# A change to a kernel

A Trainium2 kernel in raw Bass. Each change is traced through the code before it is run; then its result is given, and at the end why.

## The inputs

From the reference program:

~~~python
D_MODEL = 1024
BATCH = 1
SEQ = 256
DEPTH = 2
N_EVEN = (DEPTH + 1) // 2
N_ODD = DEPTH // 2
RMS_EPS = 1e-6
SSM_GROUP = 16
SSM_GROUPS = D_MODEL // SSM_GROUP
SSM_STATE = 64
SSM_CHUNK = 128
DT_MIN = 1e-3
DT_MAX = 1e-1
MLA_HEADS = 16
MLA_NOPE = 64
MLA_ROPE = 32
MLA_V = 64
MLA_QK = MLA_NOPE + MLA_ROPE
MLA_Q_RANK = 384
MLA_KV_RANK = 256
ROPE_THETA = 10000.0
Q_BLOCK = 128
FFN_DIM = 2816
N_EXPERTS = 8
TOP_K = 2
EXPERT_DIM = 1792
kernel_name = 'hybrid_s5_mla_moe_sandwich_adaln'
~~~

The reference program's inputs, by name, type and shape:

~~~text
x: float32 [1, 256, 1024]
c: float32 [1, 1024]
positions: int32 [1, 256]
norm_g: float32 [2, 4, 1024]
w_ada: float32 [2, 1024, 6144]
b_ada: float32 [2, 6144]
ssm_a_re: float32 [1, 64, 64]
ssm_a_im: float32 [1, 64, 64]
ssm_log_dt: float32 [1, 64]
ssm_b_re: float32 [1, 64, 64, 16]
ssm_b_im: float32 [1, 64, 64, 16]
ssm_c_re: float32 [1, 64, 16, 64]
ssm_c_im: float32 [1, 64, 16, 64]
ssm_d: float32 [1, 1024]
ssm_w_glu: float32 [1, 1024, 2048]
ffn_w_in: float32 [1, 1024, 5632]
ffn_w_out: float32 [1, 2816, 1024]
mla_w_in: float32 [1, 1024, 672]
mla_q_norm: float32 [1, 384]
mla_kv_norm: float32 [1, 256]
mla_w_uq: float32 [1, 384, 1536]
mla_w_ukv: float32 [1, 256, 2048]
mla_w_o: float32 [1, 1024, 1024]
moe_w_router: float32 [1, 1024, 8]
moe_b_router: float32 [1, 8]
moe_w_in: float32 [1, 8, 1024, 3584]
moe_w_out: float32 [1, 8, 1792, 1024]
~~~

## The kernel

This version passes the check below. Parts that the changes do not touch are left out, as marked.

~~~python
import math
from contextlib import ExitStack
import numpy as np
import concourse.bass as bass
from concourse import mybir
F32, F32R, I32, U32 = mybir.dt.float32, mybir.dt.float32r, mybir.dt.int32, mybir.dt.uint32
ALU, ACT, AX = mybir.AluOpType, mybir.ActivationFunctionType, mybir.AxisListType
P = 128
D = 1024
DT = D // P
SEQ = 256
TT = SEQ // P
EPS = 1e-6
# ... lines 14 to 21 stand in the diff
QK = NOPE + ROPE
QR, KR = 384, 256
PROJ = QR + KR + ROPE
HALF = ROPE // 2
SCALE = QK ** -0.5
NEG = -1e30
RING = 6
# ... lines 29 to 32 left out
TWO_PI_2 = float(np.float32(round((2 * math.pi - TWO_PI_1) * 2 ** 21) / 2 ** 21))
TWO_PI_3 = float(np.float32(2 * math.pi - TWO_PI_1 - TWO_PI_2))
INV_2PI = float(np.float32(1 / (2 * math.pi)))
# ... lines 36 to 39 left out
def raw_stream():
# ... lines 41 to 43 left out
    ada = list(range(24, 48))
# ... lines 45 to 73 left out
def program(nc, x_in, c_in, pos_in, norm_g, w_ada, b_ada, a_re, a_im, log_dt, b_re, b_im, c_re, c_im, d_in,
# ... lines 75 to 77 left out
    with ctx:
        KB = 1024
        BASE = 16512
        def at(name, shape, kb, dtype=F32):
            return nc.alloc_sbuf_tensor_at(name, shape, dtype, offset=BASE + int(kb * KB))
# ... lines 83 to 85 left out
            return nc.dram_tensor(name, shape, F32, kind="Internal").ap()
        RAW = at("raw", [P, RING, UNIT], 0)
        HI = at("w_hi", [P, RING, UNIT], 48, F32R)
        LO = at("w_lo", [P, RING, UNIT], 96, F32R)
        O = at("s5_out_map", [P, 2, GI, L + 1, GH], 48)
# ... lines 91 to 114 stand in the diff
        AROWS = at("a_rows", [96, 2, NS], 139.5)
        LDT = at("ldt_rows", [96, 2], 140)
        AT = at("a_t", [P, 96], 140.5)
        X = at("x", [P, TT, D], 144)
        TOK = at("tok", [P, TT, D], 152)
# ... lines 120 to 122 left out
        JUNK = at("junk", [P, 2, D], 176)
        JUNK0 = at("junk0", [P, 2, D], 188)
# ... lines 125 to 132 left out
        MROW = at("mod_rows", [4, 2, 256], 198)
# ... lines 134 to 144 left out
        PB = at("probs", [P, 2, 384], 196)
# ... lines 146 to 153 left out
        YACC = at("y_acc", [P, TT, D], 184)
# ... lines 155 to 173 left out
        IDENT = at("ident", [P, P], kc)
        VEC = at("vec_t", [P, 88], kc + .5)
        MOD = at("mod_t", [P, NSEC, DT], kc + .875)
        CS = at("rope_cs", [P, 2, TT, HALF], kc + 1.25)
        ST = at("stats", [P, 32], kc + 1.5)
# ... lines 179 to 183 left out
        PS = ctx.enter_context(nc.psum_tensor("ps", [P, 8, 512], F32))
# ... lines 185 to 196 left out
        EPSC = at("eps_c", [P, 1], kc + 3.125 + .1875)
        WSL = at("slot_w", [P, 1], kc + 3.125 + .28125)
        CNT = nc.alloc_sbuf_tensor_at("expert_counts", [P, 16], I32, offset=BASE + int((kc + 3.125 + .3125) * KB))
        INVF = at("inv_freq", [P, HALF], kc + 3.125 + .21875)
        scr_u = scratch("scr_u", [D, L, NJ])
        scr_y = scratch("scr_y", [D, L, NJ])
        scr_gate = scratch("scr_gate", [4, D])
        scr_x = scratch("scr_x", [SEQ, D])
        raw_in = [sem(f"raw_in{i}") for i in range(RING)]
# ... lines 206 to 208 left out
        def sems(text):
            return [sem(n) for n in text.split()]
        ada_used, hi_done, lo_done, unit_used = sems("ada_used hi_done lo_done unit_used")
        at_ok, ident_ok, iota_ok, rows_in, a_in, bn_in, cn_in, x_ld, pos_ld = sems(
            "at_ok ident_ok iota_ok rows_in a_in bn_in cn_in x_ld pos_ld")
        vec_ps, vec_ok, ldt_ok, at_ps, ct_ps, ct_ok, cact_ok, cb_ok = sems(
# ... lines 215 to 226 stand in the diff
        x_out, p_sb, p_rt, p_nrm, p_ps, p_f32, p_hi, p_lo = sems(
            "x_out p_sb p_rt p_nrm p_ps p_f32 p_hi p_lo")
        cs_arg, cs_ok, q_sb, q_rope, k_rope, kf_ok, vv_ok = sems(
            "cs_arg cs_ok q_sb q_rope k_rope kf_ok vv_ok")
        qk_ps, qk_sb, s_mm, s_max, e_ok, pn_ok, pt_ps, pt_sb, o_mm, o_hi, o_lo = sems(
            "qk_ps qk_sb s_mm s_max e_ok pn_ok pt_ps pt_sb o_mm o_hi o_lo")
        rc_in, tri_ok, lgt_mm, lgt_sb, lg_ps, td_ok, te_ok, msk_ok, pos_ps, hot_ok, ovf_ok = sems(
            "rc_in tri_ok lgt_mm lgt_sb lg_ps td_ok te_ok msk_ok pos_ps hot_ok ovf_ok")
        g_mm, g_f32, g_hi, g_lo, e_silu, e_prod, t_ps, t_hi, t_lo, pt1_ps, pt1_sb, ysb_ok, sc_mm, acc_ok = sems(
            "g_mm g_f32 g_hi g_lo e_silu e_prod t_ps t_hi t_lo pt1_ps pt1_sb ysb_ok sc_mm acc_ok")
        v_in = [sem(f"v_in{i}") for i in range(2)]
        v_used, v_hot, v_gps, v_x, v_gu, v_silu, v_prod, v_tps, v_t, v_y, v_sc, v_acc = sems(
            "v_used v_hot v_gps v_x v_gu v_silu v_prod v_tps v_t v_y v_sc v_acc")
        out_done = sem("out_done")
        def most_crowded(eng):
            eng.wait_ge(ovf_ok, 1)
# ... lines 243 to 252 left out
        def link(eng, s, box, ins):
            box[0] += 1
            ins.then_inc(s, 1)
            eng.wait_ge(s, box[0])
        block = ctx.enter_context(nc.Block())
        def wait_raw(eng, r):
            eng.wait_ge(raw_in[r % RING], RAW_COUNT[r])
        def step_piece(kind, s, w_in2, w_out2):
            if kind == "C":
                return "p (k n) -> p k n", dict(k=2), w_out2[s * FB:(s + 1) * FB, :].rearrange("(k p) n -> p k n", p=P)
            half = "AB".index(kind)
            src = w_in2.rearrange("(k p) (g n) -> p k g n", p=P, g=2)
# ... lines 265 to 301 left out
        def wait_raw_moe(eng, i, m):
            if isinstance(i, int):
                return wait_raw(eng, RAW_OF_W[moe_at(i, m)])
            r = RAW_OF_W[moe_at(1, m)]
            grows = RAW_COUNT[r + 6 * MSTEPS] - RAW_COUNT[r]
            eng.wait_ge(raw_in[r % RING], i * grows + (RAW_COUNT[r] - grows))
        def moe_loop(eng, pair):
            pair(0, True, False)
# ... lines 310 to 340 stand in the diff
            for src in (norm_g.rearrange("l i (t p) -> (l i t) p", p=P), d_in.rearrange("(t p) -> t p", p=P),
                        c_in.rearrange("a (t p) -> (a t) p", p=P), q_norm.rearrange("(t p) -> t p", p=P),
                        kv_norm.rearrange("(t p) -> t p", p=P)):
# ... lines 344 to 349 stand in the diff
                dst = dst.rearrange(form, **dims) if dims else dst
                for g in range(dims.get("g", 1)):
                    part = (dst[:, :, g, :], src[:, :, g, :]) if "g" in dims else (dst, src)
                    sp.dma_start(*part).then_inc(raw_in[slot], 16)
            looped = 6 * MSTEPS - 1
            for r, (kind, n) in enumerate(STREAM[:RAW_OF_W[V_MOE + looped]]):
                if r == RAW_OF_W[RING]:
                    sp.wait_ge(y2_ok, 4)
                    for tau in range(1, L, 2):
# ... lines 359 to 369 stand in the diff
                    src = w_ada[s // 6, 2 * kk * P:2 * (kk + 1) * P, (s % 6) * D:(s % 6 + 1) * D]
                    sp.dma_start(RAW[:, slot, :].rearrange("p (k n) -> p k n", k=2),
                                 src.rearrange("(k p) n -> p k n", p=P)).then_inc(raw_in[slot], 16)
                else:
                    load(slot, n)
            with sp.Fori(1, NE // 2) as i:
                for m in range(-1, looped):
                    sp.wait_ge(lo_done, moe_at(i, m - RING + 1))
                    slot = (RAW_OF_W[V_MOE] + m) % RING
                    tau, q = divmod(m + 1, 3)
                    j, s = divmod(tau - q // 2, MSTEPS)
                    if q < 2:
                        src = moe_in[bass.ds(i * 2 + j, 1), :, :].rearrange("o (k p) (g n) -> p (o k) g n", p=P, g=2)
                        dst = RAW[:, slot, :].rearrange("p (k g n) -> p k g n", k=4, g=2)
                        for g in range(2):
                            sp.dma_start(dst[:, :, g, :], src[:, 4 * q:4 * q + 4, g, s * FB:(s + 1) * FB])\
                                .then_inc(raw_in[slot], 16)
                    else:
                        src = moe_out[bass.ds(i * 2 + j, 1), s * FB:(s + 1) * FB, :].rearrange("o (k p) n -> p (o k) n", p=P)
                        sp.dma_start(RAW[:, slot, :].rearrange("p (k n) -> p k n", k=2), src).then_inc(raw_in[slot], 16)
            sp.wait_ge(lo_done, V_ALL - RING)
            load(RAW_OF_W[V_ALL - 1] % RING, V_ALL - 1)
            def pass_weights(e, k):
                w_e = moe_in[bass.ds(e, 1), :, :].rearrange("o (k p) (g n) -> p (o k) g n", p=P, g=2)
                wo_e = moe_out[bass.ds(e, 1), :, :].rearrange("o (s k p) n -> s p (o k) n", k=2, p=P)
                for s in range(MSTEPS):
                    if s == 0:
                        sp.wait_ge(v_hot, k * 3 + 1)
                    elif s >= 2:
                        sp.wait_ge(v_used, k * MSTEPS + s - 1)
# ... lines 400 to 402 left out
                    sp.dma_start(VDN[:, s % 2, :, :], wo_e[s, :, :, :]).then_inc(v_in[s % 2], 16)
            most = most_crowded(sp)
            sp.wait_ge(lo_done, V_ALL)
            second_passes(sp, most, pass_weights)
        def wait_section_free(eng, s):
            if s in GATES:
                eng.wait_ge(gate_out[GATES.index(s)], 16)
            else:
                eng.wait_ge(mod_ok, sum(1 for i in range(s + 1) if i not in GATES))
        @block.gpsimd
        def _(pool):
            chain = [0]
            def link_(ins):
                link(pool, pch, chain, ins)
# ... lines 417 to 419 left out
            for g2 in range(2):
                for c, b in enumerate((b_re, b_im)):
                    pool.dma_start(BN[g2 * NS:(g2 + 1) * NS, c, :, :],
                                   b[g2 * GI:(g2 + 1) * GI, :, :].rearrange("g p h -> p g h")).then_inc(bn_in, 16)
# ... lines 424 to 429 left out
            pool.memset(EPSC[:, :], EPS).then_inc(iota_ok, 1)
            def section_rows(s):
# ... lines 432 to 434 left out
                pool.dma_start(BROW[:, s % 2, :], b_ada[l, kind * D:(kind + 1) * D].rearrange("(c n) -> c n", c=4))\
                    .then_inc(bias_in[s % 2], 16)
                pool.dma_start(NROW[:, s % 2, :], norm_g[l, 1 if kind == 2 else 3, :].rearrange("(c n) -> c n", c=4))\
                    .then_inc(bias_in[s % 2], 16)
            def gate_store(s):
                pool.wait_ge(mrow_ok, s + 1)
                pool.dma_start(scr_gate[GATES.index(s), :].rearrange("(c n) -> c n", c=4), MROW[:, s % 2, :])\
# ... lines 442 to 458 stand in the diff
            section_rows(5)
            gate_store(5)
            pool.wait_ge(yt_ok, DT)
            pool.wait_ge(gate_out[0], 16)
            pool.dma_start(GROW[:, :], scr_gate[0, :].partition_broadcast(P)).then_inc(gate_in, 16)
            section_rows(6)
            pool.wait_ge(res_ok, TT)
# ... lines 466 to 487 left out
        def _(pe):
            mm, tr = nc.tensor.matmul, nc.tensor.transpose
# ... lines 490 to 500 left out
            tr(PS[:, 2, 0:85], ROWS[0:85, :], IDENT[0:85, 0:85]).then_inc(vec_ps, 1)
            pe.wait_ge(a_in, 48)
            pe.wait_ge(ldt_ok, 1)
            tr(PS[:, 3, 0:96], AROWS[:, :, :].rearrange("a g p -> a (g p)"), IDENT[0:96, 0:96]).then_inc(at_ps, 1)
# ... lines 505 to 511 left out
            def ada(n):
                s, kk = divmod(n, 4)
                wait_raw(pe, RAW_OF_ADA[n])
                if n == 0:
                    pe.wait_ge(cb_ok, 1)
                if kk == 0 and s >= 2 and s not in (6, 7):
                    old = s - 2
                    pe.wait_ge(wide_ok, old + 1)
                    if old not in GATES:
                        pe.wait_ge(mod_ok, sum(1 for i in range(old + 1) if i not in GATES))
                for k in range(2):
                    for c4 in range(4):
                        last = mm(PS[32 * c4:32 * c4 + 32, ada_bank(s), 0:256], CB[:, 2 * kk + k, :],
                                  RAW[:, RAW_OF_ADA[n] % RING, k * D + c4 * 256:k * D + (c4 + 1) * 256],
                                  start=kk == 0 and k == 0, stop=kk == 3 and k == 1)
                last.then_inc(ada_used, 1)
            def mod_columns(s):
                pe.wait_ge(mrow_ok, s + 1)
                for half in range(2):
                    last = mm(PS[:, ada_bank(s), 256 + half:256 + half + 7:2], MROW[0:4, s % 2, half * P:(half + 1) * P],
                              IDENT[0:4, 0:4], start=True, stop=True)
                last.then_inc(mod_ps, 1)
            def r_round(r):
                for c in range(2):
                    n = 2 * r + c
                    pe.wait_ge(rblk_ok, n + 1)
                    if n >= 2:
                        pe.wait_ge(rt_ok, n - 1)
                    for q in range(4):
                        last = tr(PS[:, 6 + c, q * P:(q + 1) * P],
                                  RBLK[:, c, q, :, :].rearrange("p t h -> p (t h)"), IDENT[:, :])
                    last.then_inc(rt_ps, 1)
            def norm(m, src):
                pe.wait_ge(n_tok, TT * (m + 1))
                for r in range(4):
                    if r >= 2:
                        pe.wait_ge(n_f32, DT * m + 2 * (r - 1))
                    for dt in (2 * r, 2 * r + 1):
                        for tt in range(TT):
# ... lines 551 to 612 stand in the diff
                for half in range(2):
                    v = V_GLU + 2 * n + half
                    wait_unit(v)
                    w = unit(v, "p (k n) -> p k n", k=4)
                    for tt in range(TT):
                        for k in range(4):
                            kt = 4 * half + k
                            if n == 0 and tt == 0:
                                pe.wait_ge(zl_ok, kt + 1)
# ... lines 622 to 625 left out
                        elif half == 1:
# ... lines 627 to 667 left out
            pe.wait_ge(res_ok, 2 * TT)
# ... lines 669 to 734 left out
            def head_values(h):
# ... lines 736 to 739 left out
                dst = PS[b * VD:(b + 1) * VD, 6 + pair % 2, 0:SEQ]
# ... lines 741 to 840 left out
            def expert_pair(i, first, last_pair):
                for tau in range(2 * MSTEPS):
# ... lines 843 to 848 left out
                    for half, m in enumerate((a, b)):
                        pe.wait_ge(lo_done, moe_at(i, m) + 1)
                        if s == 0:
                            pe.wait_ge(g_lo, e * 2 + half + 1)
# ... lines 853 to 911 left out
        def _(act):
            chain = [0]
            def link_(ins):
                link(act, ach, chain, ins)
            af, cp = nc.scalar.activation, ACT.Copy
            done = [0]
            def split_to(v_end):
                while done[0] < v_end:
                    v = done[0]
                    slot, w = v % RING, unit_width(v)
                    wait_raw(act, RAW_OF_W[v])
                    if v >= RING:
                        act.wait_ge(unit_used, v - RING + 1)
                    af(HI[:, slot, 0:w], RAW[:, RAW_OF_W[v] % RING, 0:w], cp).then_inc(hi_done, 1)
                    done[0] += 1
            act.dma_start(LDT[64:96, :], log_dt.rearrange("(x g) -> g x", x=2),
                          allow_slow_non_contiguous=True).then_inc(a_in, 16)
            for i, a in enumerate((a_re, a_im)):
                act.dma_start(AROWS[32 * i:32 * i + 32, :, :], a.rearrange("(x g) p -> g x p", x=2)).then_inc(a_in, 16)
            for c, cc in enumerate((c_re, c_im)):
# ... lines 932 to 938 stand in the diff
            af(SM[:, 18, :], SM[:, 1, :], ACT.Exp)
            af(SM[:, 19, :], SM[:, 1, :], ACT.Tanh, scale=0.5)
            af(SM[:, 20, :], SM[:, 1, :], ACT.Exp, scale=float(L)).then_inc(fun_ok, 1)
            act.wait_ge(vec_ok, 1)
# ... lines 943 to 948 stand in the diff
            def wide(s):
                act.wait_ge(ada_used, 4 * (s + 1))
                if s >= 2:
                    act.wait_ge(row_in[s % 2], 16 * (s // 2))
                af(WIDE[:, s % 2, :], PS[:, (4 if s < 6 else 6) + s % 2, 0:256], cp).then_inc(wide_ok, 1)
                act.wait_ge(wide_ok, s + 1)
                if s >= 2:
                    wait_section_free(act, s - 2)
                act.dma_start(MROW[:, s % 2, :], WIDE[0:P:32, s % 2, :]).then_inc(row_in[s % 2], 16)
            def rt_copy(n):
# ... lines 959 to 1004 stand in the diff
                              Y2[GH * tau:GH * (tau + 1), :, :, :].rearrange("p a c j -> p (a c) j")).then_inc(y_out, 16)
            act.dma_start(X[:, :, :], x_in[0].rearrange("(t p) n -> p t n", p=P)).then_inc(x_ld, 16)
            split_to(2)
            act.wait_ge(y_out, 16 * L)
            act.dma_start(YT[:, :, :, :], scr_y.rearrange("(a p) t j -> p a t j", p=P)).then_inc(yt_in, 16)
            split_to(4)
            for dt in range(DT):
                act.wait_ge(yt_ok, dt + 1)
                link_(af(H32[:, dt, :].rearrange("p (j t) -> p t j", t=L), YT[:, dt, :, :], ACT.Gelu_apprx_tanh))
                af(AH[:, dt, :], H32[:, dt, :], cp).then_inc(zh_ok, 1)
# ... lines 1015 to 1025 left out
            def residual_stats(n, pieces):
# ... lines 1027 to 1030 left out
                af(ST[:, 16:18], ST[:, 14:16], ACT.Sqrt, bias=EPSC[:, :], scale=1.0 / D).then_inc(r_rt, 1)
# ... lines 1032 to 1037 left out
            for t in range(FSTEPS):
                va = V_FFN + 3 * t - (1 if t else 0)
                for ft in range(2):
# ... lines 1041 to 1051 left out
                    af(GTH[:, f % 4, :], FP[:, f % 4, :], cp).then_inc(f_hi, 1)
# ... lines 1053 to 1075 left out
            af(ST[:, 6:8], ST[:, 2:4], ACT.Sqrt, bias=EPSC[:, :], scale=1.0 / KR).then_inc(p_rt, 1)
            for i in range(5):
                act.wait_ge(p_f32, i + 1)
                af(CQH[:, i, :], C32[:, i, :], cp).then_inc(p_hi, 1)
# ... lines 1080 to 1090 left out
            for b in range(4):
                kv = PS[:, (6 + b) % 8, :].rearrange("p (h d) -> p h d", h=4)
                af(KF[:, 0, 4 * b:4 * b + 4, 0:NOPE], kv[:, :, 0:NOPE], cp).then_inc(kf_ok, 1)
                af(VV[:, 0, 4 * b:4 * b + 4, :], kv[:, :, NOPE:], cp).then_inc(vv_ok, 1)
            split_to(V_MLA + 12)
            for i in range(H + 3):
# ... lines 1097 to 1102 left out
                if 0 <= h < H:
                    b = h % 2
                    act.wait_ge(s_max, h + 1)
                    for tt in range(TT):
                        pr = PB[:, b, 0:P] if tt == 0 else PB[:, b, P:]
                        last = af(pr, pr, ACT.Exp, bias=ST[:, 4 + 2 * b + tt:5 + 2 * b + tt], scale=SCALE,
                                  accum_out=ST[:, 8 + 2 * b + tt:9 + 2 * b + tt])
# ... lines 1110 to 1130 left out
            def gather_columns(e, b, r, first=False):
# ... lines 1132 to 1134 left out
                for q in range(4):
                    scale, shift = MOD[:, 10, 4 * r + q:4 * r + q + 1], MOD[:, 9, 4 * r + q:4 * r + q + 1]
# ... lines 1137 to 1141 left out
            def weighted_rows(e, b, first, last_expert):
# ... lines 1143 to 1147 left out
                af(YSB[:, :], PS[:, 2 * b:2 * b + 2, :].rearrange("p a n -> p (a n)"), cp,
                   scale=WSL[:, 0:1]).then_inc(ysb_ok, 1)
# ... lines 1150 to 1212 left out
            act.wait_ge(u_out, 16 * DT)
            act.wait_ge(y_out, 16 * L)
# ... lines 1215 to 1218 left out
        def _(dve):
            chain = [0]
            v_ = nc.vector
            def link_(ins):
                link(dve, dch, chain, ins)
            tt_, ts_, stt = v_.tensor_tensor, v_.tensor_scalar, v_.scalar_tensor_tensor
# ... lines 1225 to 1233 left out
            def cmul(out, x, y, t):
# ... lines 1235 to 1239 left out
                ins = tt_(out[1], out[1], t[1], ALU.add)
# ... lines 1241 to 1254 left out
            v_.tensor_copy(AROWS[64:96, :, :], LDT[64:96, :].unsqueeze(2).broadcast_to([32, 2, NS])).then_inc(ldt_ok, 1)
# ... lines 1256 to 1265 left out
            dve.wait_ge(dt_ok, 1)
            tt_(sm(1), are, sm(0), ALU.mult).then_inc(tre_ok, 1)
# ... lines 1268 to 1272 left out
            reduce_angle(sm(6, 2), sm(11, 2), sm(26, 2), 0.25).then_inc(ang_ok, 1)
            dve.wait_ge(cact_ok, 1)
            v_.tensor_copy(CB[:, :, :], ST[:, 24:32].unsqueeze(2).broadcast_to([P, DT, 32])).then_inc(cb_ok, 1)
            dve.wait_ge(fun_ok, 2)
# ... lines 1277 to 1290 left out
            tt_(sm(27), sm(27), sm(28), ALU.add)
            link_(tt_(sm(29), sm(29), sm(30), ALU.subtract))
            tt_(sm(31), sm(27), sm(24), ALU.mult)
            link_(tt_(sm(32), sm(29), sm(24), ALU.mult))
            tb = [RTMP[:, i, :].rearrange("p (g h) -> p g h", g=GI) for i in range(2)]
            dve.wait_ge(bn_in, 64)
            fb = [sm(31 + i).unsqueeze(2).broadcast_to([P, GI, GH]) for i in range(2)]
            link_(cmul([BB[:, c, :, :] for c in range(2)], fb, [BN[:, c, :, :] for c in range(2)], tb))
            def pw(t0, t1):
                return [PW[:, c, :, t0:t1] for c in range(2)]
            def tmp(n):
                return [RTMP[:, i, 0:GI * n].rearrange("p (g n) -> p g n", g=GI) for i in range(2)]
            link_(cmul(pw(2, 3), pw(1, 2), pw(1, 2), tmp(1)))
# ... lines 1304 to 1310 stand in the diff
            dve.wait_ge(bb_ok, 1)
            def r_block(r):
                g = slice(4 * r, 4 * r + 4)
                if r:
                    dve.wait_ge(rt_ps, 2 * r)
                sh = [P, 4, L, GH]
                p = [PWR[:, c, g, :].unsqueeze(3).broadcast_to(sh) for c in range(2)]
                b = [BB[:, c, g, :].unsqueeze(2).broadcast_to(sh) for c in range(2)]
                o = [RBLK[:, c, :, :, :] for c in range(2)]
                t = [RTMP[:, i, :].rearrange("p (g t h) -> p g t h", g=4, t=L) for i in range(2)]
                tt_(o[0], p[0], b[0], ALU.mult)
                tt_(t[0], p[1], b[1], ALU.mult)
                tt_(o[1], p[0], b[1], ALU.mult)
                link_(tt_(t[1], p[1], b[0], ALU.mult))
                tt_(o[0], o[0], t[0], ALU.subtract).then_inc(rblk_ok, 1)
                tt_(o[1], o[1], t[1], ALU.add).then_inc(rblk_ok, 1)
            def mod_rows(s):
                dve.wait_ge(row_in[s % 2], 16 * (s // 2 + 1))
                dve.wait_ge(bias_in[s % 2], 32 * (s // 2 + 1))
                rows = MROW[:, s % 2, :]
                if s in GATES:
                    link_(tt_(rows, rows, BROW[:, s % 2, :], ALU.add))
                    tt_(rows, rows, NROW[:, s % 2, :], ALU.mult).then_inc(mrow_ok, 1)
                else:
                    tt_(rows, rows, BROW[:, s % 2, :], ALU.add).then_inc(mrow_ok, 1)
            def mod_columns(s):
                bank = (4 if s < 6 else 6) + s % 2
                n = sum(1 for i in range(s + 1) if i not in GATES)
                dve.wait_ge(mod_ps, n)
                src = PS[:, bank, 256:256 + DT]
                l, kind = divmod(s, 6)
                if kind in (1, 4):
                    w = VEC[:, (4 * l + (0 if kind == 1 else 2)) * DT:(4 * l + (0 if kind == 1 else 2) + 1) * DT]
                    stt(out=MOD[:, s, :], in0=src, scalar=1.0, in1=w, op0=ALU.add, op1=ALU.mult).then_inc(mod_ok, 1)
                else:
                    v_.tensor_copy(MOD[:, s, :], src).then_inc(mod_ok, 1)
            def norm_rows(m, src, dst):
                dve.wait_ge(n_rt, m + 1)
                link_(v_.reciprocal(ST[:, 8:10], ST[:, 6:8]))
                for tt in range(TT):
                    ts_(dst[:, tt, :], src[:, tt, :], ST[:, 8 + tt:9 + tt], None, ALU.mult).then_inc(n_tok, 1)
# ... lines 1352 to 1354 left out
            def norm_columns(m, split=True):
                dve.wait_ge(mod_ok, 2 * (m + 1))
                for dt in range(DT):
                    dve.wait_ge(n_ps, 4 * m + dt // 2 + 1)
                    a, b = columns(m, dt)
                    ts_(H32[:, dt, :], PS[:, 6 + (dt // 2) % 2, (dt % 2) * SEQ:(dt % 2 + 1) * SEQ], a, b, ALU.mult, ALU.add)\
# ... lines 1361 to 1363 left out
                if split:
                    norm_lo(m, DT - 2)
                    norm_lo(m, DT - 1)
            def norm_lo(m, dt):
# ... lines 1368 to 1380 stand in the diff
            mod_columns(1)
            dve.wait_ge(mod_ok, 2)
            for dt in range(DT):
                dve.wait_ge(n_ps, dt // 2 + 1)
# ... lines 1385 to 1396 stand in the diff
            m = 1
            while m < NJ:
                y = [a.unsqueeze(2).broadcast_to([P, GI, m]) for a in z]
                link_(cmul([TAB[:, c, :, m:2 * m] for c in range(2)], [TAB[:, c, :, 0:m] for c in range(2)], y, tmp(m)))
                if 2 * m < NJ:
                    t1, t2 = sm(27), sm(28)
                    tt_(t1, z[0], z[0], ALU.mult)
                    tt_(t2, z[1], z[1], ALU.mult)
                    link_(tt_(nz[1], z[0], z[1], ALU.mult))
                    tt_(nz[0], t1, t2, ALU.subtract)
# ... lines 1407 to 1436 stand in the diff
            tt_(S[:, 0, :, 1:], g0, cos, ALU.mult)
            link_(tt_(t, g1, sin, ALU.mult))
            tt_(S[:, 1, :, 1:], g1, cos, ALU.mult)
            link_(tt_(S[:, 0, :, 1:], S[:, 0, :, 1:], t, ALU.subtract))
            link_(tt_(t, g0, sin, ALU.mult))
            tt_(S[:, 1, :, 1:], S[:, 1, :, 1:], t, ALU.add).then_inc(s_ok, 1)
            mod_rows(4)
            mod_columns(4)
            mod_rows(5)
            split_to(2)
            dve.wait_ge(yt_in, 16)
            for dt in range(DT):
                stt(out=YT[:, dt, :, :], in0=UT[:, dt, :, :], scalar=VEC[:, 64 + dt:65 + dt], in1=YT[:, dt, :, :],
                    op0=ALU.mult, op1=ALU.add).then_inc(yt_ok, 1)
            for dt in range(DT):
                dve.wait_ge(zh_ok, dt + 1)
                tt_(AL[:, dt, :], H32[:, dt, :], AH[:, dt, :].bitcast(F32), ALU.subtract).then_inc(zl_ok, 1)
# ... lines 1454 to 1461 left out
            def residual(n, pieces):
                dve.wait_ge(r_ss, n + 1)
                tt_(ST[:, 14:16], ST[:, 10:14:2], ST[:, 11:14:2], ALU.add).then_inc(r_sum, 1)
# ... lines 1465 to 1471 left out
                for i in range(4):
                    x = X[:, i // 2, (i % 2) * 512:(i % 2 + 1) * 512]
                    last = tt_(x, x, RES[:, i, :], ALU.add)
                    if i % 2:
                        last.then_inc(res_ok, 1)
            dve.wait_ge(x_ld, 32)
# ... lines 1478 to 1480 left out
            for t in range(FSTEPS):
                va = V_FFN + 3 * t - (1 if t else 0)
                for ft in range(2):
# ... lines 1484 to 1492 left out
                    tt_(GTL[:, f % 4, :], FP[:, f % 4, :], GTH[:, f % 4, :].bitcast(F32), ALU.subtract).then_inc(f_lo, 1)
# ... lines 1494 to 1505 left out
            dve.wait_ge(iota_ok, 1)
# ... lines 1507 to 1514 left out
            for tt in range(TT):
                q, kv = PR[:, tt, 0:QR], PR[:, tt, QR:QR + KR]
                ts_(q, q, ST[:, 8 + tt:9 + tt], None, ALU.mult)
                ts_(kv, kv, ST[:, 10 + tt:11 + tt], None, ALU.mult).then_inc(p_nrm, 1)
# ... lines 1519 to 1522 left out
            for i in range(5):
                dve.wait_ge(p_hi, i + 1)
                tt_(CQL[:, i, :], C32[:, i, :], CQH[:, i, :].bitcast(F32), ALU.subtract).then_inc(p_lo, 1)
# ... lines 1526 to 1528 left out
            def rotate(dst, src, tt, n):
                sh = [P, n, HALF]
                cos, sin = [CS[:, i, tt, :].unsqueeze(1).broadcast_to(sh) for i in range(2)]
# ... lines 1532 to 1560 left out
            for i in range(H + 3):
# ... lines 1562 to 1569 left out
                if 0 <= h < H:
# ... lines 1571 to 1574 left out
                    for tt in range(TT):
                        c0, c1 = (0, P) if tt == 0 else (P, 3 * P)
                        last = v_.tensor_tensor_reduce(
                            out=PB[:, b, c0:c1], in0=PS[:, 2 + b, c0:c1], in1=MASK[:, P if tt == 0 else 0:],
                            scale=1.0, scalar=3 * NEG, op0=ALU.add, op1=ALU.max, accum_out=ST[:, 12 + 2 * b + tt:13 + 2 * b + tt])
# ... lines 1580 to 1640 left out
            def add_piece(e, i, first, bank=7):
                tt, dh = divmod(i, 2)
                dst = YACC[:, tt, dh * 512:(dh + 1) * 512]
# ... lines 1644 to 1694 left out
            def second_pass(e, k):
# ... lines 1696 to 1720 left out
                for i in range(4):
                    dst = YACC[:, i // 2, (i % 2) * 512:(i % 2 + 1) * 512]
# ... lines 1723 to 1746 left out
~~~

## The check

Each version is built for the chip and then run in the instruction-level simulator with its race detector on. The run must end, and the outputs must be finite and agree with the reference within bounds. A version can fail by a data race, a semaphore race, a deadlock, NaN or inf, wrong values, a read of memory that it has not written, or a refusal by the build. The simulator fills memory that was never written with NaN and refuses most reads of bytes that still belong to an earlier tile. The race detector takes semaphore waits and drains, with what follows from them, as order. Queue order serves between TensorE's matmuls and transposes, except in the row-tile case below; on another engine it does not order a compute instruction's write after an earlier compute instruction's read, whatever the distance. It also counts as data races, when nothing orders them, two engines on one PSUM bank and 32-partition quadrant, reads included; two matmuls from different row tiles of one tiling mode into one bank and quadrant; and two Pool instructions in which different Q7 cores both read or both write the same 16 partitions, the cores being counted from each operand's start partition. A wait on an engine's compute instruction covers its earlier compute instructions. Most reads of SBUF or PSUM bytes last written under another tensor's name are refused, padding included.

## Change 1, to the kernel above

~~~diff
--- before.py
+++ after.py
@@ -14,8 +14,7 @@
 NG, GH, NS, L = 64, 16, 64, 8
 NJ = SEQ // L
 GI = NG // 2
-O_ON_POOL = 6
-Y_ORDER = (0, 2, 1, 3)
+STRIP_ORDER = (0, 2, 1, 3)
 FFN, NE, ED, FB = 2816, 8, 1792, 256
 FSTEPS, MSTEPS = FFN // FB, ED // FB
 H, NOPE, ROPE, VD = 16, 64, 32, 64
@@ -91,24 +90,24 @@
         RT = at("s5_in_map", [P, 2, GI, P], 84)
         M = at("s5_chunk_map", [P, NG, P], 116)
         TAB = at("s5_phase", [P, 2, GI, NJ], 148)
-        G = at("s5_g", [P, 2, GI, NJ], 156)
+        G = at("s5_g", [P, 2, GI, NJ], 84)
         XN0 = at("xn0", [P, TT, D], 156)
-        TMP = at("s5_tmp", [P, 2, GI, NJ], 164)
+        TMP = at("s5_tmp", [P, GI, NJ], 92)
         RTMP = at("s5_rtmp", [P, 2, 512], 164)
         R8T = at("s5_r8", [P, GI, NJ], 168)
-        OTMP = at("s5_otmp", [P, 2, 512], 168)
         S = at("s5_state", [P, 2, GI, NJ], 172)
-        STRIP = at("s5_strip", [P, 16, P], 172)
-        U = at("s5_u", [P, NG, NJ], 180)
+        STRIPS = [at("s5_strip_a", [P, 2, 4, P], 180), at("s5_strip_b", [P, 2, 4, P], 164)]
+        U = at("s5_u", [P, NG, NJ], 156)
         RBLK = at("s5_rblk", [P, 2, 4, L, GH], 180)
         BB = at("s5_bb", [P, 2, GI, GH], 184)
         UT = at("u_t", [P, DT, L, NJ], 188)
+        Y1 = at("s5_y1", [P, 16, P], 164)
         Y2 = at("s5_y2", [P, 16, 4, NJ], 156)
         YT = at("y_t", [P, DT, L, NJ], 152)
         BN = at("b_nat", [P, 2, GI, GH], 116)
         CN = at("c_nat", [P, 2, 4, 2, NS], 120)
-        CT = at("c_t", [P, 2, GI, GH], 124)
-        PW = at("a_pow", [P, 4, GI, L + 1], 128)
+        CT = at("c_t", [P, 2, GI, GH], 172)
+        PW = at("a_pow", [P, 2, GI, L + 1], 176)
         PWR = at("a_pow_rev", [P, 2, GI, L], 132.5)
         SM = at("s5_small", [P, 36, GI], 134.5)
         ROWS = at("param_rows", [96, P], 139)
@@ -215,12 +214,12 @@
             "vec_ps vec_ok ldt_ok at_ps ct_ps ct_ok cact_ok cb_ok")
         wide_ok, mrow_ok, mod_ps, mod_ok, gate_in, mask_ok = sems("wide_ok mrow_ok mod_ps mod_ok gate_in mask_ok")
         dch, ach, pch = sems("dve_chain act_chain pool_chain")
-        dt_ok, tre_ok, ang_ok, fun_ok, pw_ok, bb_ok = sems("dt_ok tre_ok ang_ok fun_ok pw_ok bb_ok")
+        dt_ok, tre_ok, ang_ok, fun_ok, bb_ok = sems("dt_ok tre_ok ang_ok fun_ok bb_ok")
         rblk_ok, rt_ps, rt_ok, o_ok, strip_ps, strip_ok, m_zero, m_in, tab_ok = sems(
             "rblk_ok rt_ps rt_ok o_ok strip_ps strip_ok m_zero m_in tab_ok")
         n_ss, n_rt, n_tok, n_ps, n_f32, n_hi, n_lo = sems("n_ss n_rt n_tok n_ps n_f32 n_hi n_lo")
-        u_out, u_in, v_ps, s_ok, y_ps, y2_ok, y_out, yt_in, yt_ok, zh_ok, zl_ok = sems(
-            "u_out u_in v_ps s_ok y_ps y2_ok y_out yt_in yt_ok zh_ok zl_ok")
+        u_out, u_in, v_ps, s_ok, y_ps, y1_ok, y2_ps, y2_ok, y_out, yt_in, yt_ok, zh_ok, zl_ok = sems(
+            "u_out u_in v_ps s_ok y_ps y1_ok y2_ps y2_ok y_out yt_in yt_ok zh_ok zl_ok")
         glu_mm, sig_ok, glu_ok = sems("glu_mm sig_ok glu_ok")
         r_ss, r_sum, r_rt, res_ok = sems("r_ss r_sum r_rt res_ok")
         f_mm, f_silu, f_prod, f_hi, f_lo = sems("f_mm f_silu f_prod f_hi f_lo")
@@ -310,31 +309,16 @@
             with eng.Fori(1, NE // 2 - 1) as i:
                 pair(i, False, False)
             pair(NE // 2 - 1, False, True)
-        def o_chunk(eng, link_, temps, q):
-            if q is None:
-                lags, sh = slice(L, L + 1), [P, GI, 1, GH]
-                g = slice(0, GI)
-            else:
-                lags, sh = slice(0, L), [P, 4, L, GH]
-                g = slice(4 * q, 4 * q + 4)
-            cr, ci = [CT[:, c, g, :].unsqueeze(2).broadcast_to(sh) for c in range(2)]
-            pw = [PW[:, i, g, lags].unsqueeze(3).broadcast_to(sh) for i in range(4)]
-            dst = [O[:, c, g, lags, :] for c in range(2)]
-            t0, t1 = [t.rearrange("p (g t h) -> p g t h", g=sh[1], t=sh[2]) for t in temps]
-            eng.tensor_tensor(dst[0], cr, pw[0], ALU.mult)
-            eng.tensor_tensor(dst[1], ci, pw[2], ALU.mult)
-            eng.tensor_tensor(t0, ci, pw[3], ALU.mult)
-            link_(eng.tensor_tensor(t1, cr, pw[3], ALU.mult))
-            eng.tensor_tensor(dst[0], dst[0], t0, ALU.add)
-            return eng.tensor_tensor(dst[1], dst[1], t1, ALU.add)
-        def m_blocks(eng, rows):
+        def map_slot(g):
+            return g // GI * 16 + g // 16 % 2 * GI + g % 16
+        def m_blocks(eng, part, rows):
             eng.wait_ge(m_zero, 1)
-            eng.wait_ge(strip_ok, 4)
+            eng.wait_ge(strip_ok, 2 * part + 2)
             for i in rows:
                 for c4 in range(4):
                     p0 = 32 * c4 + GH * (c4 % 2)
-                    eng.dma_start(M[GH * i:GH * (i + 1), c4:NG:4, GH * i:P], STRIP[p0:p0 + GH, :, 0:(L - i) * GH])\
-                        .then_inc(m_in, 16)
+                    eng.dma_start(M[GH * i:GH * (i + 1), 32 * part + c4:32 * part + 32:4, GH * i:P],
+                                  STRIPS[part][p0:p0 + GH, :, :, 0:(L - i) * GH].rearrange("p x b n -> p (x b) n")).then_inc(m_in, 16)
         @block.sync
         def _(sp):
             r0 = 0
@@ -344,6 +328,7 @@
                 n = src.shape[0]
                 sp.dma_start(ROWS[r0:r0 + n, :], src).then_inc(rows_in, 16)
                 r0 += n
+            sp.dma_start(XN0[:, :, :], x_in[0].rearrange("(t p) n -> p t n", p=P)).then_inc(x_ld, 16)
             def load(slot, n):
                 form, dims, src = unit_source(n)
                 dst = RAW[:, slot, 0:unit_width(n)]
@@ -359,11 +344,16 @@
                         sp.dma_start(scr_y.rearrange("(g h) t j -> h t g j", h=GH)[:, tau, :, :],
                                      Y2[GH * tau:GH * (tau + 1), :, :, :].rearrange("p a c j -> p (a c) j"))\
                             .then_inc(y_out, 16)
+                if r == RING + 8:
+                    sp.wait_ge(u_out, 16 * DT)
+                    for tau in range(L):
+                        sp.dma_start(U[GH * tau:GH * (tau + 1), :, :],
+                                     scr_u.rearrange("(g h) t j -> h t g j", h=GH)[:, tau, :, :]).then_inc(u_in, 16)
                 if r >= RING:
                     k0, n0 = STREAM[r - RING]
                     sp.wait_ge(ada_used if k0 == "ada" else lo_done, n0 + 1)
-                if r == RING + 14:
-                    m_blocks(sp, range(0, L, 2))
+                if r in (RING + 16, RING + 20):
+                    m_blocks(sp, (r - RING - 16) // 4, range(0, L, 2))
                 slot = r % RING
                 if kind == "ada":
                     s, kk = divmod(n, 4)
@@ -442,17 +432,7 @@
                     .then_inc(gate_out[GATES.index(s)], 16)
             section_rows(0)
             section_rows(1)
-            pool.wait_ge(pw_ok, 1)
-            pool.wait_ge(ct_ok, 2)
-            temps = [OTMP[:, i, :] for i in range(2)]
-            for q in range(O_ON_POOL):
-                link_(o_chunk(pool, link_, temps, q))
-            o_chunk(pool, link_, temps, None).then_inc(o_ok, 1)
             section_rows(2)
-            pool.wait_ge(o_ok, 2)
-            pool.wait_ge(rblk_ok, GI // 2)
-            pool.wait_ge(tab_ok, 1)
-            pool.memset(M[:, :, :], 0.0).then_inc(m_zero, 1)
             gate_store(2)
             section_rows(3)
             section_rows(4)
@@ -551,62 +531,71 @@
                             last = tr(PS[:, 6 + r % 2, (dt % 2) * SEQ + tt * P:(dt % 2) * SEQ + (tt + 1) * P],
                                       src[:, tt, dt * P:(dt + 1) * P], IDENT[:, :])
                     last.then_inc(n_ps, 1)
+            def strips(n):
+                k = STRIP_ORDER[n]
+                pe.wait_ge(o_ok, (4, 4, 9, 9)[n])
+                if n >= 2:
+                    pe.wait_ge(strip_ok, n - 1)
+                for g in range(16 * k, 16 * k + 16):
+                    g2, gi, c4, gq = g // GI, g % GI, g % 4, g // 4
+                    half = slice(g2 * NS, (g2 + 1) * NS)
+                    for c in range(2):
+                        last = mm(PS[32 * c4:32 * c4 + 32, 6 + n % 2, (gq % 4) * P:(gq % 4 + 1) * P],
+                                  BB[half, c, gi - gi % 2:gi - gi % 2 + 2, :].rearrange("p g h -> p (g h)"),
+                                  O[half, c, gi, 0:L, :].rearrange("p t h -> p (t h)"), start=c == 0, stop=c == 1)
+                last.then_inc(strip_ps, 1)
             for r in range(4):
                 ada(2 * r)
                 ada(2 * r + 1)
                 r_round(r)
+            r_round(4)
             mod_columns(0)
             mod_columns(1)
-            pe.wait_ge(rt_ok, 8)
+            pe.wait_ge(rt_ok, 10)
             norm(0, XN0)
             pe.wait_ge(n_f32, DT)
-            for r in range(4, 8):
+            for r in range(5, 8):
                 r_round(r)
-            for n in range(8, 12):
+            for n in range(8, 16):
                 ada(n)
-            pe.wait_ge(bb_ok, 1)
-            pe.wait_ge(o_ok, 2)
-            for g in range(NG):
-                g2, gi, c4, gq = g // GI, g % GI, g % 4, g // 4
-                half = slice(g2 * NS, (g2 + 1) * NS)
-                for c in range(2):
-                    last = mm(PS[32 * c4:32 * c4 + 32, gq // 4, (gq % 4) * P:(gq % 4 + 1) * P],
-                              BB[half, c, gi - gi % 2:gi - gi % 2 + 2, :].rearrange("p g h -> p (g h)"),
-                              O[half, c, gi, 0:L, :].rearrange("p t h -> p (t h)"), start=c == 0, stop=c == 1)
-                if g % 16 == 15:
-                    last.then_inc(strip_ps, 1)
-            for n in range(12, 16):
-                ada(n)
+            mod_columns(3)
             pe.wait_ge(u_in, 16 * L)
             pe.wait_ge(rt_ok, 16)
-            pe.wait_ge(strip_ok, 4)
             for c in range(2):
                 for gi in range(GI):
                     for g2 in range(2):
                         last = mm(PS[g2 * NS:(g2 + 1) * NS, 2 * c + gi // 16, (gi % 16) * NJ:(gi % 16 + 1) * NJ],
                                   RT[:, c, gi, g2 * NS:(g2 + 1) * NS], U[:, g2 * GI + gi, :], start=True, stop=True)
             last.then_inc(v_ps, 1)
-            mod_columns(3)
-            for n in range(16, 24):
+            pe.wait_ge(bb_ok, 1)
+            strips(0)
+            strips(1)
+            for n in range(16, 20):
                 ada(n)
-            def y_tile(g):
-                return PS[:, g // 16, (g % 16) * NJ:(g % 16 + 1) * NJ]
-            pe.wait_ge(m_in, 16 * 32)
+            strips(2)
+            strips(3)
+            for n in range(20, 24):
+                ada(n)
+            pe.wait_ge(m_in, 16 * 64)
             pe.wait_ge(s_ok, 1)
+            for g in range(NG):
+                g2, gi, c4, gq = g // GI, g % GI, g % 4, g // 4
+                half = slice(g2 * NS, (g2 + 1) * NS)
+                dst = PS[32 * c4:32 * c4 + 32, gq // 4, (gq % 4) * P:(gq % 4 + 1) * P]
+                mm(dst, U[:, g, :], M[:, map_slot(g), :], start=True, stop=False)
+                for c in range(2):
+                    last = mm(dst, S[half, c, gi, :], O[half, c, gi, 1:L + 1, :].rearrange("p t h -> p (t h)"),
+                              start=False, stop=c == 1)
+                if g % 16 == 15:
+                    last.then_inc(y_ps, 1)
+            mod_columns(4)
             for q in range(4):
-                mm(PS[:, q, :].rearrange("p (a n) -> p a n", a=16), M[96:P, 0, :], M[96:P, 0:16, 0:32], start=True, stop=False)
-            for g in range(NG):
-                mm(y_tile(g), M[:, g, :], U[:, g, :], start=False, stop=False)
-            pe.wait_ge(s_ok, 2)
-            for gi in range(GI):
-                for c in range(2):
-                    for g2 in range(2):
-                        half = slice(g2 * NS, (g2 + 1) * NS)
-                        last = mm(y_tile(g2 * GI + gi), O[half, c, gi, 1:L + 1, :].rearrange("p t h -> p (t h)"),
-                                  S[half, c, gi, :], start=False, stop=c == 1 and gi % 16 == 15)
-                if gi % 16 == 15:
-                    last.then_inc(y_ps, 2)
-            mod_columns(4)
+                pe.wait_ge(y1_ok, q + 1)
+                if q >= 2:
+                    pe.wait_ge(y2_ok, q - 1)
+                for i in range(4):
+                    last = tr(PS[:, 6 + q % 2, i * P:(i + 1) * P], Y1[:, 4 * q + i, :], IDENT[:, :])
+                last.then_inc(y2_ps, 1)
             for n in range(4):
                 if n >= 2:
                     pe.wait_ge(glu_ok, TT * (n - 1))
@@ -932,7 +921,6 @@
                 for x in range(2):
                     act.dma_start(CN[:, c, :, x, :], cc[x * GI:(x + 1) * GI, :, :]
                                   .rearrange("(k g) h p -> (g h) k p", k=4)).then_inc(cn_in, 16)
-            act.dma_start(XN0[:, :, :], x_in[0].rearrange("(t p) n -> p t n", p=P)).then_inc(x_ld, 16)
             act.wait_ge(at_ok, 1)
             af(SM[:, 0, :], AT[:, 64:96], ACT.Exp).then_inc(dt_ok, 1)
             act.wait_ge(tre_ok, 1)
@@ -943,6 +931,17 @@
             af(ST[:, 24:32], VEC[:, 72:80], ACT.Silu).then_inc(cact_ok, 1)
             act.wait_ge(ang_ok, 1)
             af(SM[:, 13:18, :], SM[:, 3:8, :], ACT.Sin).then_inc(fun_ok, 1)
+            def norm_stats(m, src, junk):
+                for tt in range(TT):
+                    if m:
+                        act.wait_ge(res_ok, (m - 1) * TT + tt + 1)
+                    last = af(junk[:, tt, :], src[:, tt, :], ACT.Square, accum_out=ST[:, tt:tt + 1])
+                last.then_inc(n_ss, 1)
+                act.wait_ge(n_ss, m + 1)
+                af(ST[:, 6:8], ST[:, 0:2], ACT.Sqrt, bias=EPSC[:, :], scale=1.0 / D).then_inc(n_rt, 1)
+            act.wait_ge(x_ld, 16)
+            act.wait_ge(iota_ok, 1)
+            norm_stats(0, XN0, JUNK0)
             for c in range(2):
                 act.wait_ge(ct_ps, c + 1)
                 af(CT[:, c, :, :].rearrange("p g h -> p (g h)"), PS[:, c, :], cp).then_inc(ct_ok, 1)
@@ -959,46 +958,43 @@
                 act.wait_ge(rt_ps, n + 1)
                 af(RT[:, n % 2, 4 * (n // 2):4 * (n // 2) + 4, :].rearrange("p g s -> p (g s)"), PS[:, 6 + n % 2, :], cp)\
                     .then_inc(rt_ok, 1)
-            def norm_stats(m, src, junk):
-                for tt in range(TT):
-                    if m:
-                        act.wait_ge(res_ok, (m - 1) * TT + tt + 1)
-                    last = af(junk[:, tt, :], src[:, tt, :], ACT.Square, accum_out=ST[:, tt:tt + 1])
-                last.then_inc(n_ss, 1)
-                act.wait_ge(n_ss, m + 1)
-                af(ST[:, 6:8], ST[:, 0:2], ACT.Sqrt, bias=EPSC[:, :], scale=1.0 / D).then_inc(n_rt, 1)
             def norm_hi(m):
                 for dt in range(DT):
                     act.wait_ge(n_f32, DT * m + dt + 1)
                     af(AH[:, dt, :], H32[:, dt, :], cp).then_inc(n_hi, 1)
-            act.wait_ge(x_ld, 16)
-            act.wait_ge(iota_ok, 1)
-            norm_stats(0, XN0, JUNK0)
-            for n in range(8):
+            def strip_copies(part):
+                for n in (2 * part, 2 * part + 1):
+                    act.wait_ge(strip_ps, n + 1)
+                    af(STRIPS[part][:, n % 2, :, :].rearrange("p a n -> p (a n)"), PS[:, 6 + n % 2, :], cp).then_inc(strip_ok, 1)
+            for n in range(10):
                 rt_copy(n)
                 if n == 3:
                     wide(0)
-            wide(1)
+                if n == 7:
+                    wide(1)
             for dt in range(DT):
                 act.wait_ge(n_f32, dt + 1)
                 act.dma_start(scr_u.rearrange("(a p) t j -> p a t j", p=P)[:, dt, :, :], UT[:, dt, :, :]).then_inc(u_out, 16)
-            for n in range(8, 16):
+            for n in range(10, 16):
                 rt_copy(n)
             wide(2)
+            act.wait_ge(tab_ok, 1)
+            for g in range(0, NG, 16):
+                last = af(M[:, g:g + 16, :], IDENT[:, :].unsqueeze(1).broadcast_to([P, 16, P]), cp, scale=0.0)
+            last.then_inc(m_zero, 1)
+            wide(3)
+            strip_copies(0)
+            m_blocks(act, 0, range(1, L, 2))
+            wide(4)
+            strip_copies(1)
+            m_blocks(act, 1, range(1, L, 2))
+            wide(5)
             for q in range(4):
-                act.wait_ge(strip_ps, q + 1)
-                af(STRIP[:, 4 * q:4 * q + 4, :].rearrange("p a n -> p (a n)"), PS[:, q, :], cp).then_inc(strip_ok, 1)
-            act.wait_ge(u_out, 16 * DT)
-            for tau in range(L):
-                act.dma_start(U[GH * tau:GH * (tau + 1), :, :], scr_u.rearrange("(g h) t j -> h t g j", h=GH)[:, tau, :, :])\
-                    .then_inc(u_in, 16)
-            m_blocks(act, range(1, L, 2))
-            wide(3)
-            wide(4)
-            wide(5)
-            for n, q in enumerate(Y_ORDER):
-                act.wait_ge(y_ps, n + 1)
-                af(Y2[:, 4 * q:4 * q + 4, :, :].rearrange("p a c j -> p (a c j)"), PS[:, q, :], cp).then_inc(y2_ok, 1)
+                act.wait_ge(y_ps, q + 1)
+                af(Y1[:, 4 * q:4 * q + 4, :].rearrange("p a n -> p (a n)"), PS[:, q, :], cp).then_inc(y1_ok, 1)
+            for q in range(4):
+                act.wait_ge(y2_ps, q + 1)
+                af(Y2[:, 4 * q:4 * q + 4, :, :].rearrange("p a c j -> p (a c j)"), PS[:, 6 + q % 2, :], cp).then_inc(y2_ok, 1)
             act.wait_ge(y2_ok, 4)
             for tau in range(0, L, 2):
                 act.dma_start(scr_y.rearrange("(g h) t j -> h t g j", h=GH)[:, tau, :, :],
@@ -1304,7 +1300,6 @@
             for m in (2, 4):
                 y = [a.broadcast_to([P, GI, m]) for a in pw(m, m + 1)]
                 link_(cmul(pw(m + 1, 2 * m + 1), pw(1, m + 1), y, tmp(m)))
-            ts_(PW[:, 2:4, :, :], PW[:, 0:2, :, :], -1.0, None, ALU.mult).then_inc(pw_ok, 1)
             for t in range(L):
                 last = v_.tensor_copy(PWR[:, :, :, t], PW[:, 0:2, :, L - 1 - t])
             last.then_inc(bb_ok, 1)
@@ -1368,13 +1363,23 @@
                 dve.wait_ge(n_hi, DT * (m - 1) + dt + 1)
                 tt_(AL[:, dt, :], H32[:, dt, :], AH[:, dt, :].bitcast(F32), ALU.subtract).then_inc(n_lo, 1)
             def o_part(q):
-                dve.wait_ge(ct_ok, 2)
-                return o_chunk(v_, link_, [RTMP[:, i, :] for i in range(2)], q)
+                if q is None:
+                    lags, sh, g = slice(L, L + 1), [P, GI, 1, GH], slice(0, GI)
+                else:
+                    lags, sh, g = slice(0, L), [P, 4, L, GH], slice(4 * q, 4 * q + 4)
+                cr, ci = [CT[:, c, g, :].unsqueeze(2).broadcast_to(sh) for c in range(2)]
+                pr, pi = [PW[:, c, g, lags].unsqueeze(3).broadcast_to(sh) for c in range(2)]
+                dst = [O[:, c, g, lags, :] for c in range(2)]
+                t0, t1 = [RTMP[:, c, :].rearrange("p (g t h) -> p g t h", g=sh[1], t=sh[2]) for c in range(2)]
+                tt_(dst[0], cr, pr, ALU.mult)
+                tt_(dst[1], ci, pr, ALU.mult)
+                tt_(t0, ci, pi, ALU.mult)
+                link_(tt_(t1, cr, pi, ALU.mult))
+                tt_(dst[0], dst[0], t0, ALU.subtract)
+                return stt(out=dst[1], in0=dst[1], scalar=-1.0, in1=t1, op0=ALU.mult, op1=ALU.subtract)
             norm_rows(0, XN0, XN0)
-            for r in range(4):
+            for r in range(5):
                 r_block(r)
-            dve.wait_ge(rblk_ok, 8)
-            link_(o_part(O_ON_POOL))
             mod_rows(0)
             mod_rows(1)
             mod_columns(0)
@@ -1385,12 +1390,10 @@
                 a, b = columns(0, dt)
                 src = PS[:, 6 + (dt // 2) % 2, (dt % 2) * SEQ:(dt % 2 + 1) * SEQ].rearrange("p (j t) -> p t j", t=L)
                 ts_(UT[:, dt, :, :], src, a, b, ALU.mult, ALU.add).then_inc(n_f32, 1)
-            r_block(4)
-            dve.wait_ge(rblk_ok, 10)
-            link_(o_part(O_ON_POOL + 1))
-            v_.memset(TAB[:, 0, :, 0:1], 1.0).then_inc(o_ok, 1)
             for r in range(5, 8):
                 r_block(r)
+            dve.wait_ge(rblk_ok, 16)
+            v_.memset(TAB[:, 0, :, 0:1], 1.0)
             link_(v_.memset(TAB[:, 1, :, 0:1], 0.0))
             z = [sm(17), sm(15)]
             nz = [sm(33), sm(34)]
@@ -1407,30 +1410,31 @@
                     link_(ts_(nz[1], nz[1], 2.0, None, ALU.mult))
                     z, nz = nz, z
                 m *= 2
-            dve.wait_ge(o_ok, 2)
             v_.memset(R8T[:, :, 0:1], 0.0)
             v_.tensor_copy(R8T[:, :, 1:], sm(20).unsqueeze(2).broadcast_to([P, GI, NJ - 1])).then_inc(tab_ok, 1)
             dve.wait_ge(tab_ok, 1)
             mod_rows(2)
             mod_rows(3)
             mod_columns(3)
+            dve.wait_ge(ct_ok, 2)
+            for n, q in enumerate([*range(GI // 4), None]):
+                o_part(q).then_inc(o_ok, 1)
+                dve.wait_ge(o_ok, n + 1)
             dve.wait_ge(v_ps, 1)
             cos, sin = TAB[:, 0, :, :], TAB[:, 1, :, :]
             vv = [PS[:, 2 * c:2 * c + 2, :].rearrange("p b (g j) -> p (b g) j", j=NJ) for c in range(2)]
-            t = TMP[:, 0, :, :]
+            t = TMP[:, :, :]
             tt_(G[:, 0, :, :], vv[0], cos, ALU.mult)
             link_(tt_(t, vv[1], sin, ALU.mult))
             tt_(G[:, 1, :, :], vv[1], cos, ALU.mult)
             link_(tt_(G[:, 0, :, :], G[:, 0, :, :], t, ALU.add))
-            ins = tt_(t, vv[0], sin, ALU.mult)
-            ins.then_inc(s_ok, 1)
-            dve.wait_ge(s_ok, 1)
+            link_(tt_(t, vv[0], sin, ALU.mult))
             link_(tt_(G[:, 1, :, :], G[:, 1, :, :], t, ALU.subtract))
             flat = lambda a: a.rearrange("p g j -> p (g j)")
             for c in range(2):
                 last = v_.tensor_tensor_scan(flat(G[:, c, :, :]), flat(R8T[:, :, :]), flat(G[:, c, :, :]), 0.0, ALU.mult, ALU.add)
             link_(last)
-            dve.wait_ge(m_in, 16 * 32)
+            dve.wait_ge(m_in, 16 * 64)
             v_.memset(S[:, :, :, 0:1], 0.0)
             g0, g1 = [G[:, c, :, 0:NJ - 1] for c in range(2)]
             cos, sin, t = cos[:, :, 0:NJ - 1], sin[:, :, 0:NJ - 1], t[:, :, 0:NJ - 1]
~~~

### Trace

1. Hunks in order.
- Constants: `O_ON_POOL` and `Y_ORDER` go, `STRIP_ORDER` comes.
- Buffers: G 84, TMP 92 (4 KB), two STRIPS (180, 164), U 156, Y1 164, CT 172, PW 176 (two planes).
- Semaphores: `pw_ok` goes; `y1_ok` and `y2_ps` come.
- `o_chunk` goes; `map_slot` and a two-part `m_blocks` come.
- sync: loads XN0, loads U at r=14, runs `m_blocks` at r=22 and 26.
- gpsimd: O work and the M memset go.
- PE: `strips` in banks 6/7, r_round 4 early, y now as [j, (t h)] followed by a transpose.
- act: early `norm_stats`, M zeroing, strip copies, Y1 and Y2 copies.
- dve: all O chunks, r_block 4 early, `s_ok` reduced to one increment.

2. Bytes (KB). O 48-84, RT 84-116, M 116-148, TAB 148-156, U/XN0/Y2 156-164, RTMP/strip_b 164-168, R8T 168-172, Y1 164-172, CT 172-176, PW 176-178.25, S 172-180, RBLK/strip_a 180-184, BB 184-188, UT 188-196. Each alias needs an order.

3. U over XN0. SP waits `u_out` 16*8. Those DMAs follow `n_f32`, which follows `n_ps`, which follows the PE reads of XN0. Is U's load stuck behind RAW? At r=14 slots up to r=13 are loaded, while u_out needs only ada 0..7. No cycle there.

4. XN0 load and `norm_stats(0)`. `x_ld` 16 and `iota_ok` 1 are awaited before Square. JUNK0 shares UT's bytes; DVE writes UT after `n_rt`, which ACT issues after waiting `n_ss`. Closed.

5. r_block and RTMP. r_block(4) follows r_block(3) directly; does t[0] overwrite a pending read? It waits `rt_ps` 8. PE reaches that after `rblk_ok` 8, the increment on the reads of t. r_block(5) waits `rt_ps` 10, supplied by the early r_round(4). After r_block(7), `rblk_ok` 16 precedes the table code. PE's r_round(4) needs `rt_ok` 7 and 8; ACT copies 0..7, with wide(0) needing ada_used 4 and wide(1) needing 8, both issued earlier by PE. `rt_ok` 10 then guards norm's use of banks 6/7, and `n_f32` 8 guards r_round(5).

6. `o_part`. For q=0: dst0 = cr·pr, dst1 = ci·pr, t0 = ci·pi, t1 = cr·pi linked; then dst0 - t0 and -dst1 - t1. The old negated planes gave the same signs. q=None has shape [P,32,1,16], 512 elements, fitting RTMP. The loop has nine trips, and `o_ok` is awaited at n+1 each time, so the next write of t0 is ordered. PW's dropped negation was only an extra between the linked cmul and the PWR copies.

7. Does M's zeroing destroy something live? M covers BN, CN, PWR, SM, the parameter rows and AT. ACT waits `tab_ok` 1, on the R8T copy after every printed SM and PWR read by DVE. CN was read before `ct_ps`, which ACT awaited. ACT's own SM reads and writes came before `fun_ok`, awaited by DVE before tab_ok. IDENT times 0.0 gives zero, and four instructions cover 64 slots. The final increment covers the earlier ones.

8. Strips. n=0: k=0, g 0..15, gi 0..15, bank 6, rows 0-63. n=1: k=2, g 32..47, bank 7, rows 64-127. n=2: k=1, bank 6, lower half. n=3: k=3, bank 7, upper half. One 64-row tile is used per bank, so different row tiles do not meet there. Chunks 0..3 cover gi 0..15, so `o_ok` 4 suffices; 9 covers the rest. Bank 6 is rewritten after `strip_ok` 1, bank 7 after 2. The first strip follows `rt_ok` 16.

9. Strip buffers. strip_a replaces RBLK after ACT awaited every `rt_ps`. strip_b replaces RTMP after `strip_ps` 3, behind o_ok 9. Later DVE code uses TMP, not RTMP. In neither case is a reader left.

10. Slots. Strip part 0, x=1, b=0, c4=0 goes to M slot 16; `map_slot(32)` = 16. For part 1: map_slot(16)=32 and map_slot(48)=48. Source and destination are both [16, 8, (8-i)*16]. DMAs: 2 parts × 2 engines × 4 rows × 4 = 64, matching 16*64.

11. A possible deadlock: SP at r=22. Taking the first 24 entries as ada 0..23 (`raw_stream`'s body is mostly left out), it waits ada_used 17, then strip_ok 2. PE does strips 0 and 1 before ada 16, and ada 20, 21 are already loaded. At r=26 it waits ada_used 21; ada 20 follows strips 3 and needs wide_ok 4 and mod_ok 3. DVE does mod_columns(3) before the O chunks. PE's mod_columns(3) needs mrow_ok 4; wide(3) follows only tab_ok and ada 15. wide(4) needs gate_out[0], which gpsimd stores after mrow_ok 3. No later DVE step is needed, so DVE's `m_in` wait ends.

12. V and G. V writes banks 0-3 after `rt_ok` 16, hence after ACT's CT copies. G and TMP take RT's bytes after `v_ps`. The scan is linked. S replaces CT and PW after o_ok 9 and bb_ok. `s_ok` 1, on the last S write, covers the reads of V, R8T and TAB; no printed wait for 2 remains. HI slots 4 and 5 reach G later, behind y_ps and s_ok.

13. y. Group g writes quadrant g%4 of bank g//16, columns (g//4%4)*128. First matmul has start=True, the next two accumulate, and the group ends before another begins in that bank and quadrant. The Trainium skill's PSUM page says the start clears bits, not data, so finished columns survive. Banks 0,1 see only lower-half S tiles, banks 2,3 only upper-half; the U matmul is a 128-row tile, another mode. Product U^T·M is the old M^T·U transposed, likewise S^T·O.

14. Y1 and Y2. Y1 over strip_b and R8T: y_ps follows m_in 1024 and s_ok. Y1[(c4 j), gq, (t h)] transposes to Y2[(t h), gq, c4, j], and g = 4gq+c4 matches the output DMA. Banks 6/7 were last read by strip copies; m_in implies strip_ok 4. q=2 and q=3 wait y2_ok 1 and 2. Y2 over U: all U matmuls precede the transposes on PE. YT over Y2 waits y_out; X over M and TAB waits y2_ok 4. GLU's first use waits `zl_ok`, behind those copies.

15. Removed waits: pw_ok is replaced by DVE's own order with bb_ok, and OTMP's o_ok 2 has no aliased bytes left. Semaphores grow by one net; the total is not printed. BROW, NROW and WIDE placement is left out.

16. No fault follows from the printed lines. The riskiest new access is ACT's zeroing of M over SM, closed by `act.wait_ge(tab_ok, 1)`; next is strip_b over RTMP, closed by `o_ok` 9. The forecast is a pass.

Verdict before the run: it passes the check (chance of passing: 86 in 100).

### Result

The version passed the check. It also gave the right result on a Trainium2 chip.

## Why change 1 passed

A near version failed with a semaphore race:

~~~text
SemaphoreRace: DVE (I-9601) waits for semaphore $156 m_in >= 1024, which can be met by Activation (I-7355) (incremented it to 16), Activation (I-7356) (incremented it to 32), Activation (I-7357) (incremented it to 48), SP (I-221) (incremented it to 64), Activation (I-7358) (incremented it to 80), SP (I-222) (incremented it to 96), Activation (I-7359) (incremented it to 112), SP (I-223) (incremented it to 128), Activation (I-7360) (incremented it to 144), SP (I-224) (incremented it to 160), Activation (I-7361) (incremented it to 176), SP (I-225) (incremented it to 192), Activation (I-7362) (incremented it to 208), SP (I-226) (incremented it to 224), Activation (I-7363) (incremented it to 240) [cut]
~~~

From that version to this one:

~~~diff
--- before.py
+++ after.py
@@ -310,14 +310,14 @@
                 pair(i, False, False)
             pair(NE // 2 - 1, False, True)
+        def map_slot(g):
+            return g // GI * 16 + g // 16 % 2 * GI + g % 16
         def m_blocks(eng, part, rows):
             eng.wait_ge(m_zero, 1)
             eng.wait_ge(strip_ok, 2 * part + 2)
-            dst = M[:, :, :].rearrange("p (x y b c) n -> p x y b c n", x=2, y=2, b=4)
             for i in rows:
                 for c4 in range(4):
                     p0 = 32 * c4 + GH * (c4 % 2)
-                    for x in range(2):
-                        eng.dma_start(dst[GH * i:GH * (i + 1), x, part, :, c4, GH * i:P],
-                                      STRIPS[part][p0:p0 + GH, x, :, 0:(L - i) * GH]).then_inc(m_in, 16)
+                    eng.dma_start(M[GH * i:GH * (i + 1), 32 * part + c4:32 * part + 32:4, GH * i:P],
+                                  STRIPS[part][p0:p0 + GH, :, :, 0:(L - i) * GH].rearrange("p x b n -> p (x b) n")).then_inc(m_in, 16)
         @block.sync
         def _(sp):
@@ -583,5 +583,5 @@
                 half = slice(g2 * NS, (g2 + 1) * NS)
                 dst = PS[32 * c4:32 * c4 + 32, gq // 4, (gq % 4) * P:(gq % 4 + 1) * P]
-                mm(dst, U[:, g, :], M[:, g, :], start=True, stop=False)
+                mm(dst, U[:, g, :], M[:, map_slot(g), :], start=True, stop=False)
                 for c in range(2):
                     last = mm(dst, S[half, c, gi, :], O[half, c, gi, 1:L + 1, :].rearrange("p t h -> p (t h)"),
~~~

The easiest place to break is the fill of `M`. PE reads every slot of `M` after `pe.wait_ge(m_in, 16 * 64)`, and DVE waits for the same count before it writes `S`. The wait means "all landed" only if it counts 64 DMAs on `m_in` and any further increment is ordered after the wait or after those 64. Here `m_blocks` issues 2 parts × 2 engines × 4 rows × 4 `c4` = 64 DMAs of 16, so 1024 is the full total.

The near version had an inner `for x in range(2)` with one DMA each. That makes 128 DMAs and a total of 2048. Its DVE wait, `m_in >= 1024`, could be met by different halves of them from Activation and SP, which is what the message lists. The DMA page of the Trainium skill gives the reason: a count proves landing only when it is the full one of the DMAs in flight, and the writes of separate DMAs are not ordered. PE's wait has the same fault on the printed count, so PE could read blocks not yet landed; harm on a chip is likely but not run.

Merging `x` and `b` into one run of slots stepped by 4 needs a new order of `M`. `M[:, map_slot(g), :]` keeps the reader in step: part 0, x=1, b=0, c4=0 lands in slot 16, and `map_slot(32)` is 16.

The trace in hindsight. The forecast was right. Step 10 decided it: 64 DMAs against 16*64, and slots that match `map_slot`; steps 8 and 9 close the strip buffers and banks. Step 11 has one false phrase, "wide(3) follows only tab_ok and ada 15": `wide` also waits `row_in[1]` 16 and, through `wait_section_free(act, 1)`, `mod_ok` 2. Both come from earlier work, so no cycle results. Step 11 took the order of the first 24 stream entries from a mostly left-out `raw_stream`, and step 15 left the placement of BROW, NROW and WIDE and the semaphore total open. The pass settles these for the check.

To carry over. When a change splits or merges the DMAs that feed one semaphore, recount all increments over parts, engines, rows and inner loops, and compare the total with each wait. If a merge reorders the destination, map one index from each half through the reader's formula.
